# A change to a kernel

A Trainium2 kernel in Tile. Each change is traced through the code before it is run; then its result is given, and at the end why.

## The inputs

From the reference program:

~~~python
D_MODEL = 1024
BATCH = 1
SEQ = 128
DEPTH = 1
DEC_BATCH = 1
DEC_SEQ = 1024
PAST_LEN = 128
GRID_W = 64
D_RNN = 1024
N_LRU_HEADS = 4
LRU_HEAD_DIM = D_RNN // N_LRU_HEADS
LRU_C = 8.0
CONV_W = 4
CONV_LEFT = 2
CONV_RIGHT = 1
D_FNET = 512
N_FNET_GROUPS = 8
FNET_GROUP_DIM = D_FNET // N_FNET_GROUPS
N_IN = 2 * D_RNN + D_FNET + 2 * D_MODEL
D_FF = ((8 * D_MODEL + 3 * 256 - 1) // (3 * 256)) * 256
EPS = 1e-6
kernel_name = "hybrid_rglru_fnet_diffusion_step"
_drawn_inputs = setup_inputs
def setup_inputs(seed: int = 0) -> dict:
    key = jax.random.key(seed)
    ks = jax.random.split(key, 26)
    f32 = jnp.float32
    nrm = lambda k, s, sc: jax.random.normal(k, s, f32) * sc
    u = jax.random.uniform(ks[15], (DEPTH, 2, D_RNN), f32, minval=0.9, maxval=0.999)
    a0 = u ** (1.0 / LRU_C)
    lru_lambda = jnp.log(a0) - jnp.log1p(-a0)
    return {
        "x_prompt": nrm(ks[0], (BATCH, SEQ, D_MODEL), 1.0),
        "x_sample": nrm(ks[1], (DEC_BATCH, DEC_SEQ, D_MODEL), 1.0),
        "state_lru": nrm(ks[2], (DEC_BATCH, DEPTH, 2, D_RNN), 0.5),
        "c": nrm(ks[3], (DEC_BATCH, D_MODEL), 1.0),
        "c_ctx": nrm(ks[4], (D_MODEL,), 1.0),
        "norm1_g": 1.0 + nrm(ks[5], (DEPTH, D_MODEL), 0.02),
        "norm2_g": 1.0 + nrm(ks[6], (DEPTH, D_MODEL), 0.02),
        "ada_w": nrm(ks[7], (DEPTH, D_MODEL, 6 * D_MODEL), 0.02),
        "ada_b": nrm(ks[8], (DEPTH, 6 * D_MODEL), 0.02),
        "w_in": nrm(ks[9], (DEPTH, D_MODEL, N_IN), D_MODEL ** -0.5),
        "b_in": nrm(ks[10], (DEPTH, N_IN), 0.02),
        "conv_w": nrm(ks[11], (DEPTH, CONV_W, D_RNN), CONV_W ** -0.5),
        "conv_b": nrm(ks[12], (DEPTH, D_RNN), 0.02),
        "lru_wa": nrm(ks[13], (DEPTH, 2, N_LRU_HEADS, LRU_HEAD_DIM, LRU_HEAD_DIM), LRU_HEAD_DIM ** -0.5),
        "lru_ba": nrm(ks[14], (DEPTH, 2, D_RNN), 0.02),
        "lru_wx": nrm(ks[16], (DEPTH, 2, N_LRU_HEADS, LRU_HEAD_DIM, LRU_HEAD_DIM), LRU_HEAD_DIM ** -0.5),
        "lru_bx": nrm(ks[17], (DEPTH, 2, D_RNN), 0.02),
        "lru_lambda": lru_lambda,
        "w_lru_out": nrm(ks[18], (DEPTH, D_RNN, D_MODEL), D_RNN ** -0.5),
        "w_fnet_out": nrm(ks[19], (DEPTH, D_FNET, D_MODEL), D_FNET ** -0.5),
        "w_out": nrm(ks[20], (DEPTH, D_MODEL, D_MODEL), D_MODEL ** -0.5),
        "ffn_w_in": nrm(ks[21], (DEPTH, D_MODEL, 2 * D_FF), D_MODEL ** -0.5),
        "ffn_w_out": nrm(ks[22], (DEPTH, D_FF, D_MODEL), D_FF ** -0.5),
        "final_g": 1.0 + nrm(ks[23], (D_MODEL,), 0.02),
    }
def setup_inputs(seed=0):
    import zlib
    import numpy as np
    out = dict(_drawn_inputs(seed))
    spreads = {}
    factors = {'norm1_g': 4.608, 'norm2_g': 7.801, 'lru_ba': 8.0, 'lru_bx': 7.469, 'final_g': 2.907}
    for name, (base, spread) in spreads.items():
        noise = np.random.default_rng([zlib.crc32(name.encode()), seed]).standard_normal(out[name].shape)
        drawn = base * np.exp(spread * noise) if base else spread * noise
        out[name] = __import__('jax').numpy.asarray(drawn.astype(out[name].dtype))
    for name, factor in factors.items():
        out[name] = (out[name] * factor).astype(out[name].dtype)
    return out
~~~

## The kernel

This version passes the check below. Parts that the changes do not touch are left out, as marked.

~~~python
import math
import sys
from contextlib import ExitStack
import numpy as np
import concourse.bass as bass
import concourse.tile as tile
from concourse import mybir
from concourse._compat import with_exitstack
F32 = mybir.dt.float32
F32R = mybir.dt.float32r
AF = mybir.ActivationFunctionType
ALU = mybir.AluOpType
PSUM = bass.MemoryType.PSUM
DRAM = bass.MemoryType.DRAM
P = 128
D = 1024
KD = D // P
LAT = 1024
CTX = 128
T = LAT + CTX
CH = T // 3
NF = 9 * 64 + CTX
FF = 2816
NJ = FF // P
GRPS = [[0, 1]] + [list(range(s, s + 4)) for s in range(2, NJ, 4)]
EPS = 1e-6
NT = 33
DBG = False
MARGIN = 2.0
_VECS = [("n1g", 8), ("n2g", 8), ("fg", 8), ("b_in", 36), ("cw", 32), ("cb", 8), ("ba", 16), ("bx", 16),
         ("lam", 16), ("st", 16), ("ada_b", 48), ("c", 16)]
VOFF, NV = {}, 0
for _n, _w in _VECS:
    VOFF[_n] = NV
    NV += _w
def v3(ap):
    return ap.rearrange("p (c n) -> p c n", c=3)
class Step:
    def __init__(self, t, pe, post=None, pieces=(), pre=None, before=None, quiet=False):
        self.t, self.pe, self.post, self.pieces, self.pre, self.before = t, pe, post, list(pieces), pre, before
        self.quiet = quiet
        self.cap = 3 - max(1, len(self.pieces))
@with_exitstack
def kernel_body(ctx: ExitStack, tc: tile.TileContext, xT, vecs, cbc, bfb, ada1, ada2, w_in, w_xf, gatew,
                         w_lru, w_fnet, w_out, w_uv, w_ff, w_ff2, dftc, dftx, identd, y_out, st_out):
    nc = tc.nc
    nc_v, nc_a, nc_p, nc_t, nc_s = nc.vector, nc.scalar, nc.gpsimd, nc.tensor, nc.sync
    cst = ctx.enter_context(tc.tile_pool(name="cst", bufs=1))
    wraw = ctx.enter_context(tc.tile_pool(name="wraw", bufs=3))
    whl = ctx.enter_context(tc.tile_pool(name="whl", bufs=3))
    lp = ctx.enter_context(tc.tile_pool(name="lp", bufs=4))
    tp = ctx.enter_context(tc.tile_pool(name="tp", bufs=NT))
    sm = ctx.enter_context(tc.tile_pool(name="sm", bufs=2))
    psz = ctx.enter_context(tc.tile_pool(name="psz", bufs=2, space=PSUM))
    psa = ctx.enter_context(tc.tile_pool(name="psa", bufs=2, space=PSUM))
    dr = ctx.enter_context(tc.tile_pool(name="dr", bufs=1, space=DRAM))
    ctx.enter_context(tc.manual_schedule())
    held = []
    def live():
        held[:] = [t for t in held if sys.getrefcount(t) > 3]
        return len(held)
    def TT(name, dt=F32, shape=(P, T)):
        t = tp.tile(list(shape), dt, name=name, tag="T")
        held.append(t)
        return t
    def LL(name, shape=(P, T)):
        return lp.tile(list(shape), F32, name=name, tag="L")
    def Z(name="z"):
        return psz.tile([P, 3, 512], F32, name=name, tag="z")
    def A(name="a"):
        return psa.tile([P, 512], F32, name=name, tag="a")
    gelu_d = dr.tile([KD, P, T], F32, name="gelu_d")
    p_d = dr.tile([KD, P, T], F32, name="p_d")
    sga_d = dr.tile([KD, P, T], F32, name="sga_d")
    sgb_d = dr.tile([KD, P, T], F32, name="sgb_d")
    gbob_d = dr.tile([KD, P, T], F32, name="gbob_d")
    vec = cst.tile([P, NV], F32, name="vec")
    nc_s.dma_start(vec[:], vecs)
    ident = cst.tile([P, P], F32, name="ident")
    nc_s.dma_start(ident[:], identd)
    adaw = {}
    def ada_load(q):
        adaw[q] = []
        for k in range(0, KD, 2):
            t = TT(f"ada{q}_{k}", shape=(P, 2, 512))
            nc_s.dma_start(t[:], ada1[q, k // 2])
            adaw[q].append(t)
# ... lines 88 to 93 left out
    def V(name, i=0, n=1):
        return vec[:, VOFF[name] + i:VOFF[name] + i + n]
    ones = cst.tile([P, P], F32, name="ones")
    nc_v.memset(ones, 1.0)
    omean = cst.tile([P, 2], F32, name="omean")
    nc_v.memset(omean, 1.0 / D)
    epst = cst.tile([P, 1], F32, name="epst")
    nc_v.memset(epst, EPS)
    stt = cst.tile([P, 16], F32, name="stt")
    s1 = cst.tile([P, 2, 8], F32, name="s1")
    b1 = cst.tile([P, 2, 8], F32, name="b1")
    mod1 = cst.tile([P, 2, 2, 2], F32, name="mod1")
    mods = cst.tile([P, 4, 2, 8], F32, name="mods")
    s2 = cst.tile([P, 2, 8], F32, name="s2")
    spn = cst.tile([P, 16], F32, name="spn")
    spp = cst.tile([P, 16], F32, name="spp")
    csil = cst.tile([P, 16], F32, name="csil")
# ... lines 111 to 113 left out
    state = {"dma": 0, "prep": 0}
    raws, hls = {}, {}
    def piece_dma(i):
        src = pieces[i]
        r = wraw.tile([P, 1024], F32, name="wr", tag="wr")
        nc_s.dma_start(r[:], src)
        raws[i] = r
    cost = {"A": 0.0, "D": 0.0}
    def piece_prep(i):
        r = raws.pop(i)
        h = whl.tile([P, 2, 1024], F32R, name="hl", tag="hl")
        nc_a.copy(h[:, 0], r)
        (nc_p if i in on_pool else nc_v).tensor_sub(h[:, 1], r, h[:, 0].bitcast(F32))
        hls[i] = h
        cost["A"] += 1.1
        cost["D"] += 1.25
    def advance(dma_to, prep_to):
        prep_to = min(prep_to, len(pieces))
        dma_to = min(dma_to, len(pieces))
        while state["prep"] < prep_to:
            if state["dma"] <= state["prep"]:
                piece_dma(state["dma"])
                state["dma"] += 1
            piece_prep(state["prep"])
            state["prep"] += 1
        while state["dma"] < dma_to:
            piece_dma(state["dma"])
            state["dma"] += 1
    def mm3(ps, hl, wk, ks, xhi, xlo, first, last):
        for k in ks:
            whi = hl[:, 0, wk(k) * P:(wk(k) + 1) * P]
            wlo = hl[:, 1, wk(k) * P:(wk(k) + 1) * P]
            passes = ((whi, xhi[k]), (whi, xlo[k]), (wlo, xhi[k]))
            for i, (w, xx) in enumerate(passes):
                for c in range(3):
                    nc_t.matmul(ps[:, c, :CH], w, xx[:, c * CH:(c + 1) * CH],
                                start=(k == first and i == 0), stop=(k == last and i == 2))
    def split(src, hi, lo, eng=None):
        (eng or nc_v.tensor_copy)(hi, src)
        nc_v.tensor_sub(lo, src, hi.bitcast(F32))
    def stat_sum(acc, lo, hi):
        n = (hi - lo) // P
        st = A("st")
        for t in range(n):
            nc_t.matmul(st[:, 2 * t:2 * t + 2], acc[:, lo + t * P:lo + t * P + P], omean[:], start=True, stop=True)
        r = sm.tile([P, 18], F32, name="r", tag="r")
        nc_a.activation(r[:, :2 * n], st[:, :2 * n], AF.Sqrt, bias=epst[:])
        rr = sm.tile([P, 18], F32, name="rr", tag="rr")
        nc_v.reciprocal(rr[:, :2 * n], r[:, :2 * n])
        return rr
    def stat_bcast(rr, dst):
        for t, o in enumerate(dst):
            dg = sm.tile([P, P], F32, name="dg", tag="dg", bufs=4)
            if t % 3 == 2:
                nc_a.mul(dg, ident, rr[:, 2 * t:2 * t + 1])
            else:
                nc_v.tensor_scalar(dg, ident, rr[:, 2 * t:2 * t + 1], None, op0=ALU.mult)
            nc_t.matmul(o, ones[:], dg[:], start=True, stop=True)
    acc = LL("acc")
    nc_a.activation(acc, x[0], AF.Square)
    for k in range(1, KD):
        sq = LL("sq")
        nc_a.activation(sq, x[k], AF.Square)
        nc_v.tensor_add(acc, acc, sq)
    def softplus():
        sp = LL("sp", (P, 144))
        lam = V("lam", 0, 16)
        nl = sp[:, 0:16]
        nc_v.tensor_scalar(nl, lam, -1.0, None, op0=ALU.mult)
        na = sp[:, 16:32]
        nc_v.tensor_tensor(na, nl, lam, op=ALU.min)
        ey = sp[:, 32:48]
        nc_a.activation(ey, na, AF.Exp)
        e2 = sp[:, 48:64]
        nc_v.tensor_scalar(e2, ey, 2.0, None, op0=ALU.add)
        e2r = sp[:, 64:80]
        nc_v.reciprocal(e2r, e2)
        zz = sp[:, 80:96]
        nc_v.tensor_mul(zz, ey, e2r)
        z2 = sp[:, 96:112]
        nc_v.tensor_mul(z2, zz, zz)
        ser = sp[:, 112:128]
        nc_v.memset(ser, 1.0 / 19.0)
        for n in range(17, 0, -2):
            nc_v.tensor_mul(ser, ser, z2)
            nc_v.tensor_scalar(ser, ser, 1.0 / n, None, op0=ALU.add)
        nc_v.tensor_mul(ser, ser, zz)
        pm = sp[:, 128:144]
        nc_v.tensor_scalar(pm, nl, 0.0, None, op0=ALU.max)
        nc_v.scalar_tensor_tensor(spp, ser, 2.0, pm, op0=ALU.mult, op1=ALU.add)
        nc_v.tensor_scalar(spn, spp, -8.0, None, op0=ALU.mult)
        nc_v.tensor_scalar(spp, spp, 8.0, None, op0=ALU.mult)
    hhi, hlo = [None] * KD, [None] * KD
    def ada_quarter(q):
        ps = A("adaps")
        for k in range(KD):
            nc_t.matmul(ps[:2, :], csil[:, 2 * k:2 * k + 2], adaw[q][k // 2][:, k % 2, :],
                        start=(k == 0), stop=(k == KD - 1))
        del adaw[q]
        row = LL("row", (P, 512))
        nc_a.copy(row[:2, :], ps[:2, :])
        return row
    def ada_cols(q, row):
        tr = A("tr")
        for i in range(4):
            nc_t.matmul(tr[:, 2 * i:2 * i + 2], row[:2, i * P:(i + 1) * P], ident[:2, :2], start=True, stop=True)
        trv = tr[:, :8].rearrange("p (s k v) -> p s v k", s=2, k=2)
        ks = slice(2 * q, 2 * q + 2)
        for v in range(2):
            nc_v.tensor_add(b1[:, v, ks], trv[:, 0, v, :], V("ada_b", 2 * q, 2))
            nc_v.scalar_tensor_tensor(s1[:, v, ks], trv[:, 1, v, :], 1.0, V("ada_b", 8 + 2 * q, 2),
                                      op0=ALU.add, op1=ALU.add)
            nc_v.tensor_mul(s1[:, v, ks], s1[:, v, ks], V("n1g", 2 * q, 2))
    def make_h(k):
        nc_a.activation(x[k][:, :LAT], x[k][:, :LAT], AF.Identity, bias=b1[:, 0, k:k + 1], scale=s1[:, 0, k:k + 1])
        nc_a.activation(x[k][:, LAT:], x[k][:, LAT:], AF.Identity, bias=b1[:, 1, k:k + 1], scale=s1[:, 1, k:k + 1])
        hhi[k] = TT(f"hhi{k}", F32R)
        hlo[k] = TT(f"hlo{k}", F32R)
        split(x[k], hhi[k], hlo[k], nc_a.copy)
    bg = []
    def drain(n=0):
        while len(bg) > n:
            bg.pop(0)[0]()
    def zpost_sigmoid_spill(dst, bi):
        def post(ps, m):
            s = TT("sg")
            nc_a.activation(v3(s[:]), ps[:, :, :CH], AF.Sigmoid, bias=V("b_in", bi + m))
            nc_p.dma_start(dst[m], s[:])
            cost["A"] += 1.3
        return post
    def zstep(piece, post, m, hi=None, lo=None, free=False):
        box = {}
        def pe(hl):
            ps = Z()
            box["ps"] = ps
            mm3(ps, hl[0], lambda k: k, range(KD), hi or hhi, lo or hlo, 0, KD - 1)
            if free:
                (hi or hhi).clear()
                (lo or hlo).clear()
        return Step(11.75, pe, lambda: post(box["ps"], m), [piece])
    def yr_post(ps, m):
        s = TT("gel")
        nc_a.activation(v3(s[:]), ps[:, :, :CH], AF.Gelu_apprx_tanh, bias=V("b_in", 8 + m))
        nc_p.dma_start(gelu_d[m], s[:])
        cost["A"] += 1.3
    env = {}
    def ada_dot(w, out):
        for v in range(2):
            nc_v.scalar_tensor_tensor(env["j"], w, 1.0, env["c"][v], op0=ALU.mult, op1=ALU.mult,
                                      accum_out=out[:, v:v + 1])
    def ada_tail_load(part2):
        if part2:
            env["h"] = []
            for k in range(6, 8):
                for part in range(2):
                    t = TT(f"adah{k}{part}", shape=(P, 1024))
                    nc_s.dma_start(t[:], ada2[part, k])
                    env["h"].append(t)
            return
        env["c"] = [TT(f"cb{v}", shape=(P, 1024)) for v in range(2)]
        for v in range(2):
            nc_s.dma_start(env["c"][v][:], cbc[v:v + 1, :].to_broadcast([P, 1024]))
        env["j"] = TT("junk", shape=(P, 1024))
    def ada_tail(k):
        for part in range(2):
            ada_dot(env["h"].pop(0), mod1[:, part, :, k - 6])
        for v in range(2):
            nc_v.tensor_add(b1[:, v, k:k + 1], mod1[:, 0, v, k - 6:k - 5], V("ada_b", k))
            nc_v.scalar_tensor_tensor(s1[:, v, k:k + 1], mod1[:, 1, v, k - 6:k - 5], 1.0, V("ada_b", 8 + k),
                                      op0=ALU.add, op1=ALU.add)
            nc_v.tensor_mul(s1[:, v, k:k + 1], s1[:, v, k:k + 1], V("n1g", k))
    def ada_tasks():
        def load(n):
            t = LL("adar", (P, 1024))
            nc_s.dma_start(t[:], ada2[2 + n // 8, n % 8])
            env[n] = t
        def start():
            load(0)
            load(1)
        def dot(n):
            if n + 2 < 32:
                load(n + 2)
            ada_dot(env[n], mods[:, n // 8, :, n % 8])
            del env[n]
# ... lines 298 to 330 left out
    def gate_steps(b):
# ... lines 332 to 334 left out
        for g in range(4):
            def pe(hl, g=g):
                ps = Z()
                box["ps"] = ps
                if g == 0:
                    box["hl"] = hl[0]
                mm3(ps, box["hl"], lambda k, g=g: 2 * g + k - 2 * hd, (2 * hd, 2 * hd + 1), xchi, xclo,
                    2 * hd, 2 * hd + 1)
            def post(g=g):
                t = TT(f"g{b}_{g}")
                d = g // 2
                nc_a.activation(v3(t[:]), box["ps"][:, :, :CH], AF.Sigmoid,
                                bias=V("ba" if g % 2 == 0 else "bx", 8 * d + b))
                box["g", g] = t
                cost["A"] += 1.3
                if g == 3:
                    bg.extend(lru_tasks(b, box))
                    if b % 2 == 1:
                        for q in (b - 1, b):
                            del xchi[q], xclo[q]
# ... lines 355 to 359 left out
        a, sq = [None, None], [None, None]
        e = {}
        def f_load():
            e["gel"] = LL("gelr")
            nc_s.dma_start(e["gel"][:], gelu_d[b])
        def f_exp(d):
            a[d] = TT(f"a{b}{d}")
            nc_a.activation(a[d], r[d], AF.Exp, scale=spn[:, 8 * d + b:8 * d + b + 1])
        def f_tanh(d):
            nc_a.activation(r[d], r[d], AF.Tanh, scale=spp[:, 8 * d + b:8 * d + b + 1])
        def f_ix(d):
            nc_v.tensor_mul(gi[d], gi[d], xc[b])
        def f_sq(d):
            sq[d] = TT(f"sq{b}{d}")
            nc_a.activation(sq[d], a[d], AF.Square)
        def f_m2(d):
            nc_v.scalar_tensor_tensor(r[d], sq[d], 1.0, r[d], op0=ALU.add, op1=ALU.mult)
        def f_sqrt(d):
            nc_a.activation(r[d], r[d], AF.Sqrt)
# ... lines 379 to 386 left out
                def rv(t, lo, hi):
                    return t[:, lo:hi][:, ::-1]
# ... lines 389 to 393 left out
        def f_rec():
            nc_v.tensor_add(sq[0], sq[0], sq[1])
# ... lines 396 to 412 left out
    F = {}
# ... lines 414 to 421 left out
    def xf_step(hf):
        box = {}
        def pe(hl):
            zs = [Z(), Z()]
            box["zs"] = zs
            for t in range(9):
                ps = zs[t // 6][:, (t % 6) // 2, (t % 2) * 256:(t % 2) * 256 + 256]
                for k in range(KD):
                    hl_k = hl[k // 4]
                    rh = hl_k[:, 0, (k % 4) * 256:(k % 4) * 256 + 256]
                    rl = hl_k[:, 1, (k % 4) * 256:(k % 4) * 256 + 256]
                    def tok(h):
                        if t == 8:
                            return h[:, LAT:]
                        return h[:, t:LAT:8]
                    nc_t.matmul(ps, tok(hhi[k]), rh, start=(k == 0), stop=False)
                    nc_t.matmul(ps, tok(hhi[k]), rl, start=False, stop=False)
                    nc_t.matmul(ps, tok(hlo[k]), rh, start=False, stop=(k == KD - 1))
        def post():
            xs = [TT(f"X{hf}{q}", shape=(P, 4, 256)) for q in range(3)]
            fx["X", hf] = xs
            bias = fx["dx"][:, None, 256 + 256 * hf:512 + 256 * hf]
            for t in range(0, 9, 2):
                n = 2 if t < 8 else 1
                z = box["zs"][t // 6][:, (t % 6) // 2, :n * 256].rearrange("p (a b) -> p a b", a=n)
                nc_v.tensor_add(xs[t // 4][:, t % 4:t % 4 + n, :], z, bias.to_broadcast([P, n, 256]))
            cost["D"] += 3.5
            box.clear()
        return Step(23.5, pe, post, [w_xf[hf, 0], w_xf[hf, 1]], before=xf_before if hf == 0 else None)
    def dft_a(ct):
        def pe(hl):
            X = fx["X", ct // 2]
            c0 = (ct % 2) * P
            u = TT("u", shape=(P, 2, 72, 8))
            uv = u.rearrange("p c n i -> p c i n")
            for q in range(4):
                ps = A()
                for e in range(2):
                    i = 2 * q + e
                    nc_t.matmul(ps[:, e * 144:(e + 1) * 144], X[i // 4][:, i % 4, c0:c0 + P],
                                fx["dc"][:, 0:144], start=True, stop=True)
                pv = ps[:, :288].rearrange("p (e c n) -> p c e n", e=2, c=2)
                nc_a.copy(uv[:, 0, 2 * q:2 * q + 2, :], pv[:, 0])
                nc_v.tensor_copy(uv[:, 1, 2 * q:2 * q + 2, :], pv[:, 1])
            fx["U", ct] = u
            uc = TT("uc", shape=(P, 256))
            ps = A()
            nc_t.matmul(ps[:, :256], X[2][:, 0, c0:c0 + P], fx["dx"][:, 0:256], start=True, stop=True)
            nc_v.tensor_copy(uc, ps[:, :256])
            fx["Uc", ct] = uc
            if ct % 2 == 1:
                del fx["X", ct // 2]
            cost["A"] += 2.0
            cost["D"] += 2.4
        return Step(2.6, pe)
    def dft_b(ct):
        def pe(hl):
            u = fx.pop(("U", ct)).rearrange("p c n i -> p c (n i)")
            va = TT("va", shape=(P, 4, 256))
            vb = TT("vb", shape=(P, 256))
            dc = fx["dc"]
            for q in range(3):
                ps = A()
                n = 2 if q < 2 else 1
                m = P if q < 2 else 64
                for e in range(n):
                    j = 2 * q + e
                    o = ps[:m, e * 256:(e + 1) * 256]
                    nc_t.matmul(o, u[:, 0, P * j:P * j + m], dc[:, 144:400], start=True, stop=False)
                    nc_t.matmul(o, u[:, 1, P * j:P * j + m], dc[:, 400:656], start=False, stop=True)
                if q < 2:
                    (nc_a.copy if q else nc_v.tensor_copy)(va[:, 2 * q:2 * q + 2, :],
                                                           ps[:].rearrange("p (e n) -> p e n", e=2))
                else:
                    nc_v.tensor_copy(vb[:m, :], ps[:m, :256])
            fx["V", ct] = (va, vb)
            cost["A"] += 0.7
            cost["D"] += 1.1
        return Step(4.3, pe)
    def dft_c(ct):
        def pe(hl):
            va, vb = fx.pop(("V", ct))
            uc = fx.pop(("Uc", ct))
            f = TT(f"F{ct}", shape=(P, NF))
            F[ct] = f
            dc = fx["dc"]
            ps = A()
            for e in range(4):
                o = ps[:, e * P:(e + 1) * P]
                nc_t.matmul(o, va[:, e, 0:P], dc[:, 656:784], start=True, stop=False)
                nc_t.matmul(o, va[:, e, P:256], dc[:, 784:912], start=False, stop=True)
            nc_a.copy(f[:, 0:512], ps)
            ps = A()
            o = ps[:, :64]
            nc_t.matmul(o, vb[:64, 0:P], dc[:64, 656:720], start=True, stop=False)
            nc_t.matmul(o, vb[:64, P:256], dc[:64, 784:848], start=False, stop=True)
            o = ps[:, 64:192]
            nc_t.matmul(o, dc[:, 144:272], uc[:, 0:P], start=True, stop=False)
            nc_t.matmul(o, dc[:, 400:528], uc[:, P:256], start=False, stop=True)
            nc_v.tensor_copy(f[:, 512:NF], ps[:, :192])
            cost["A"] += 0.7
            cost["D"] += 0.4
# ... lines 524 to 533 left out
    def load_l(key, src):
        t = LL("ld")
        nc_s.dma_start(t[:], src)
        lbox[key] = t
    def ob_step(m):
        box = {}
        def pe(hl):
            ps = Z()
            box["ps"] = ps
            for k in range(4):
                w = [[hl[0][:, e, (4 * r + k) * P:(4 * r + k + 1) * P] for e in range(2)] for r in range(2)]
                for r, c, lo, n in ((0, 0, 0, 352), (0, 1, 352, 352), (1, 2, 64, 448)):
                    for i, (we, x_) in enumerate(((0, fhi), (0, flo), (1, fhi))):
                        nc_t.matmul(ps[:, c, :n], w[r][we], x_[k][:, lo:lo + n],
                                    start=(k == 0 and i == 0), stop=(k == 3 and i == 2))
        def post():
            g = TT("gbob")
            s = lbox.pop(("sgb", m))
            ps = box["ps"]
            nc_v.tensor_mul(g[:, 0:352], ps[:, 0, :352], s[:, 0:352])
            nc_v.tensor_mul(g[:, 352:576], ps[:, 1, :224], s[:, 352:576])
            nc_v.tensor_mul(g[:, LAT:], ps[:, 1, 224:352], s[:, LAT:])
            def rows(t):
                return t[:, 576:LAT].rearrange("p (r w) -> p r w", w=64)[:, ::-1, :]
            pv = ps[:, 2, :448].rearrange("p (r w) -> p r w", w=64)
            nc_v.tensor_mul(rows(g)[:, :, 63:0:-1], pv[:, :, 1:64], rows(s)[:, :, 63:0:-1])
            nc_v.tensor_mul(rows(g)[:, :, 0:1], pv[:, :, 0:1], rows(s)[:, :, 0:1])
            nc_p.dma_start(gbob_d[m], g[:])
            cost["D"] += 2.2
            if m == KD - 1:
                fhi.clear()
                flo.clear()
        return Step(5.9, pe, post, [w_fnet[m]], pre=lambda: load_l(("sgb", m), sgb_d[m]))
    phi, plo = [None] * KD, [None] * KD
    def p_tasks():
        def f(k):
            t = LL("pl")
            nc_s.dma_start(t[:], p_d[k])
            lbox["p", k] = t
# ... lines 573 to 580 left out
        def __init__(self):
            self.c = [None] * 3
        def __getitem__(self, key):
            c = key[1].start // CH
            return self.c[c]
    mhi, mlo = [Packed() for _ in range(KD)], [Packed() for _ in range(KD)]
    unit = {"a": [None, 3], "b": [None, 3]}
    def unit_new(c):
        u = unit["b" if c == 2 else "a"]
        if u[1] == 3:
            u[0], u[1] = TT("mx", F32R, (P, 3, CH)), 0
        u[1] += 1
        return u[0][:, u[1] - 1, :]
    def oa_post(ps, m):
# ... lines 595 to 598 left out
        for c in range(3):
            sc = s[:, c * CH:(c + 1) * CH]
            mhi[m].c[c] = unit_new(c)
            nc_a.copy(mhi[m].c[c], sc)
# ... lines 603 to 605 left out
        cost["A"] += 1.4
    x2 = [None] * KD
    acc2 = {}
    def resid(dst, ps, gq, m, src, lo, hi):
        e = min(hi, LAT)
        nc_v.scalar_tensor_tensor(dst[:, lo:e], ps[:, :e - lo], mods[:, gq, 0, m:m + 1], src[:, lo:e],
                                  op0=ALU.mult, op1=ALU.add)
        if e < hi:
            nc_v.scalar_tensor_tensor(dst[:, e:hi], ps[:, e - lo:hi - lo], mods[:, gq, 1, m:m + 1], src[:, e:hi],
                                      op0=ALU.mult, op1=ALU.add)
    def resid2(dst, ps, gq, m, src):
        nc_v.scalar_tensor_tensor(dst[:, :768].rearrange("p (c n) -> p c n", c=2), ps[:, 0:2, :CH],
                                  mods[:, gq, 0, m:m + 1], src[:, :768].rearrange("p (c n) -> p c n", c=2),
                                  op0=ALU.mult, op1=ALU.add)
    def accum_sq(m, lo, hi, add, new=None):
        if lo not in acc2:
            if "a" not in acc2:
                acc2["a"] = LL("acc2")
            acc2[lo] = True
            nc_a.activation(acc2["a"][:, lo:hi], x2[m][:, lo:hi], AF.Square)
        else:
            s = (new or LL)("sq2", shape=(P, hi - lo))
            nc_a.activation(s, x2[m][:, lo:hi], AF.Square)
            add(acc2["a"][:, lo:hi], acc2["a"][:, lo:hi], s)
    def mm_chunks(ps, hl, ks, xhi, xlo, cs, bank):
        for k in ks:
            whi = hl[:, 0, k * P:(k + 1) * P]
            wlo = hl[:, 1, k * P:(k + 1) * P]
            for i, (w, xx) in enumerate(((whi, xhi[k]), (whi, xlo[k]), (wlo, xhi[k]))):
                for c in cs:
                    nc_t.matmul(bank(ps, c), w, xx[:, c * CH:(c + 1) * CH],
                                start=(k == 0 and i == 0), stop=(k == KD - 1 and i == 2))
    def wo_step(m, second):
        box = {}
        def pe(hl):
            if not second:
                box["ps"] = Z()
                mm_chunks(box["ps"], hl[0], range(KD), mhi, mlo, (0, 1), lambda ps, c: ps[:, c, :CH])
                if m >= 5:
                    lbox["wo", m] = hl[0]
            else:
                box["ps"] = A()
                w = lbox.pop(("wo", m)) if m >= 5 else hl[0]
                mm_chunks(box["ps"], w, range(KD), mhi, mlo, (2,), lambda ps, c: ps[:, :CH])
            if m == (4 if second else KD - 1):
                for k in range(KD):
                    for c in ((2,) if second else (0, 1)):
                        mhi[k].c[c] = mlo[k].c[c] = None
                unit["b" if second else "a"][0] = None
        def post():
            src = lbox.pop(("x", m, second))
            if not second:
                x2[m] = TT(f"x2_{m}")
                resid2(x2[m], box["ps"], 0, m, src)
                accum_sq(m, 0, 768, nc_v.tensor_add)
                cost["D"] += 1.9
                cost["A"] += 0.9
            else:
                nc_v.scalar_tensor_tensor(x2[m][:, 768:LAT], box["ps"][:, :256], mods[:, 0, 0, m:m + 1],
                                          src[:, :256], op0=ALU.mult, op1=ALU.add)
                nc_v.scalar_tensor_tensor(x2[m][:, LAT:], box["ps"][:, 256:CH], mods[:, 0, 1, m:m + 1],
                                          src[:, 256:CH], op0=ALU.mult, op1=ALU.add)
                accum_sq(m, 768, T, nc_p.tensor_add)
                cost["D"] += 0.7
                cost["A"] += 0.6
        def pre():
            n = CH if second else 768
            t = LL("ld", (P, n))
            nc_s.dma_start(t[:], xT[m][:, 768:] if second else xT[m][:, :768])
            lbox["x", m, second] = t
        return Step(3.95 if second else 7.85, pe, post, [] if second and m >= 5 else [w_out[m]], pre=pre)
    h2hi, h2lo = [None] * KD, [None] * KD
    nb = {}
    def norm2_sum(lo, hi):
        nb["rr"] = stat_sum(acc2["a"], lo, hi)
    def norm2_bcast01():
        z = Z("bc")
        nb["bc"] = z
        stat_bcast(nb["rr"], [z[:, t // 3, (t % 3) * P:(t % 3 + 1) * P] for t in range(6)])
    def norm2_bcast2():
        a = A("bc")
        nb["bc"] = a
        stat_bcast(nb["rr"], [a[:, t * P:(t + 1) * P] for t in range(3)])
    def two(ap):
        return ap.rearrange("p (c n) -> p c n", c=2)
    def norm2_tasks01():
        ts = {}
        def f(k):
            h2hi[k] = TT(f"h2hi{k}", F32R)
            h2lo[k] = TT(f"h2lo{k}", F32R)
            ts[k] = LL("n2t", (P, 768))
            nc_v.scalar_tensor_tensor(two(ts[k][:]), two(x2[k][:, :768]), s2[:, 0, k:k + 1],
                                      nb["bc"][:, 0:2, :CH], op0=ALU.mult, op1=ALU.mult)
            nc_a.activation(h2hi[k][:, :768], ts[k], AF.Identity, bias=mods[:, 1, 0, k:k + 1])
        def g(k):
            if k == 0:
                f(0)
            if k + 1 < KD:
                f(k + 1)
            nc_v.scalar_tensor_tensor(h2lo[k][:, :768], ts.pop(k), mods[:, 1, 0, k:k + 1],
                                      h2hi[k][:, :768].bitcast(F32), op0=ALU.add, op1=ALU.subtract)
        return [((lambda k=k: g(k)), 0.9, 2.0) for k in range(KD)]
    def norm2_all2():
        ts = {}
        parts = ((0, 768, LAT), (1, LAT, T))
        def f(k):
            ts[k] = LL("n2t", (P, CH))
            for v, lo, hi in parts:
                o = slice(lo - 768, hi - 768)
                nc_v.scalar_tensor_tensor(ts[k][:, o], x2[k][:, lo:hi], s2[:, v, k:k + 1], nb["bc"][:, o],
                                          op0=ALU.mult, op1=ALU.mult)
                nc_a.activation(h2hi[k][:, lo:hi], ts[k][:, o], AF.Identity, bias=mods[:, 1, v, k:k + 1])
        f(0)
        for k in range(KD):
            if k + 1 < KD:
                f(k + 1)
            t = ts.pop(k)
            for v, lo, hi in parts:
                nc_v.scalar_tensor_tensor(h2lo[k][:, lo:hi], t[:, lo - 768:hi - 768], mods[:, 1, v, k:k + 1],
                                          h2hi[k][:, lo:hi].bitcast(F32), op0=ALU.add, op1=ALU.subtract)
    shi, slo = {}, {}
    fbox = {}
    def u_post(ps, j):
        s = LL("sil")
        nc_a.activation(v3(s[:]), ps[:, :, :CH], AF.Silu)
        fbox["u", j] = s
        cost["A"] += 1.3
    def v_post(ps, j):
        s = fbox["u", j]
        nc_v.tensor_mul(v3(s[:]), ps[:, :, :CH], v3(s[:]))
        cost["D"] += 1.4
    def s_split(j):
        shi[j] = TT("shi", F32R)
        slo[j] = TT("slo", F32R)
        split(fbox.pop(("u", j)), shi[j], slo[j])
        cost["D"] += 2.1
    def fo_step(gi, m, split_after):
        js = GRPS[gi]
        n = len(js)
        per = 8 // n
        box = {}
        def pe(hl):
            ps = Z()
            box["ps"] = ps
            if m % per == 0:
                fbox["w"] = hl[0]
            mm3(ps, fbox["w"], lambda j: (m % per) * n + j - js[0], js, shi, slo, js[0], js[-1])
        def post():
            resid2(x2[m], box["ps"], 3, m, x2[m])
            resid(x2[m], box["ps"][:, 2, :], 3, m, x2[m], 768, T)
            cost["D"] += 1.6
            if m == KD - 1:
                for j in js:
                    del shi[j], slo[j]
                if split_after is not None:
                    s_split(split_after)
        return Step(1.47 * n, pe, post, [w_ff[gi - 1, m // 2] if n == 4 else w_ff2[m // 4]] if m % per == 0 else [])
    SPANS = ((640, T), (0, CH), (CH, 640))
    def last_step(si, ms):
        lo, hi = SPANS[si]
        js = GRPS[-1]
        box = {}
        def pe(hl):
            if hl:
                fbox["w"] = [(t[:, 0], t[:, 1]) for t in hl]
                r = wraw.tile([P, 1024], F32, name="wr", tag="wr")
                nc_s.dma_start(r[:], w_ff[len(GRPS) - 2, 3])
                wh, wl = TT("wh", F32R, (P, 1024)), TT("wl", F32R, (P, 1024))
                split(r, wh, wl, nc_a.copy)
                fbox["w"].append((wh, wl))
            ps = Z()
            box["ps"] = ps
            for b, m in enumerate(ms):
                w = fbox["w"][m // 2]
                for j in js:
                    o = (m % 2) * 4 + j - js[0]
                    whi, wlo = w[0][:, o * P:(o + 1) * P], w[1][:, o * P:(o + 1) * P]
                    for i, (ww, xx) in enumerate(((whi, shi[j]), (whi, slo[j]), (wlo, shi[j]))):
                        nc_t.matmul(ps[:, b, :hi - lo], ww, xx[:, lo:hi], start=(j == js[0] and i == 0),
                                    stop=(j == js[-1] and i == 2))
        def post():
            for b, m in enumerate(ms):
                resid(x2[m], box["ps"][:, b, :], 3, m, x2[m], lo, hi)
                accum_sq(m, lo, hi, nc_p.tensor_add, TT)
        return Step(0.0, pe, post, [w_ff[len(GRPS) - 2, q] for q in range(3)] if si == 0 and ms[0] == 0 else [])
    def final_bcast(si):
        lo, hi = SPANS[si]
        a = A("bc")
        nb["bc"] = a
        stat_bcast(nb["rr"], [a[:, t * P:(t + 1) * P] for t in range((hi - lo) // P)])
    def final_out(si):
        lo, hi = SPANS[si]
        for k in range(KD):
            t = TT("yt", shape=(P, hi - lo))
            nc_v.scalar_tensor_tensor(t, x2[k][:, lo:hi], V("fg", k), nb["bc"][:, :hi - lo], op0=ALU.mult,
                                      op1=ALU.mult)
            nc_s.dma_start(y_out[k][:, lo:hi], t[:])
    steps = []
    for m in range(KD):
        steps.append(zstep(w_in[8 + m], yr_post, m))
    gbp = zpost_sigmoid_spill(sgb_d, 28)
    gap = zpost_sigmoid_spill(sga_d, 20)
    gs = [zstep(w_in[28 + m], gbp, m) for m in range(KD)] + [zstep(w_in[20 + m], gap, m, free=m == KD - 1) for m in range(KD)]
    def g():
        return gs.pop(0)
    steps += [g(), g()]
    for hd in range(4):
        steps.append(zstep(w_in[2 * hd], xr_post, 2 * hd))
        steps.append(zstep(w_in[2 * hd + 1], xr_post, 2 * hd + 1))
        steps.append(g())
        steps.extend(gate_steps(2 * hd))
        steps.append(g())
        steps.extend(gate_steps(2 * hd + 1))
    steps += [g(), g()]
    steps += [xf_step(0), dft_a(0), xf_step(1), dft_b(0), dft_a(1), g(), dft_c(0), dft_b(1), dft_a(2), g(),
              dft_c(1), dft_b(2), dft_a(3), dft_c(2), dft_b(3), g(), dft_c(3)]
    gs[0].before = f_split
    steps += gs
    ob = [ob_step(m) for m in range(KD)]
    ob[0].before = lambda: bg.extend(p_tasks())
    steps += ob
    oa = []
    for m in range(KD):
        s = zstep(w_lru[m], oa_post, m, phi, plo, m == KD - 1)
        s.pre = lambda m=m: (load_l(("sga", m), sga_d[m]), load_l(("gbob", m), gbob_d[m]))
        oa.append(s)
    oa[0].before = drain
    steps += oa
    wo1 = [wo_step(m, False) for m in range(KD)]
    wo1[6].cap, wo1[7].cap = 1, 0
    steps += wo1
    wo2 = [wo_step(m, True) for m in (7, 6, 5, 0, 1, 2, 3, 4)]
    wo2[0].cap, wo2[1].cap = 0, 1
    wo2[1].before = lambda: norm2_sum(0, 768)
    wo2[2].before = lambda: (norm2_bcast01(), bg.extend(norm2_tasks01()))
    for q, n in ((3, 6), (4, 4), (5, 2), (6, 1), (7, 0)):
        wo2[q].before = lambda n=n: drain(n)
    for q in wo2:
        q.quiet = True
    steps += wo2
    uvs = []
    for j in range(NJ):
        uvs.append([zstep(w_uv[j], u_post, j, h2hi, h2lo), zstep(w_uv[NJ + j], v_post, j, h2hi, h2lo)])
    uv0 = {}
    def uv0_pe(hl):
        drain()
        bank = lambda ps, c: ps[:, c, :CH]
        zu, zv = Z(), Z()
        mm_chunks(zu, hl[0], range(0, 4), h2hi, h2lo, (0, 1), bank)
        norm2_sum(768, T)
        mm_chunks(zu, hl[0], range(4, 8), h2hi, h2lo, (0, 1), bank)
        norm2_bcast2()
# ... lines 858 to 862 left out
    def uv0_post():
        zu, zv = uv0.pop("z")
        u_post(zu, 0)
        v_post(zv, 0)
        s_split(0)
# ... lines 868 to 870 left out
    def add_uv(j, defer):
        u, v = uvs[j]
        if not defer:
            p0 = v.post
            v.post = lambda: (p0(), s_split(j))
        steps.extend([u, v])
        done_uv.add(j)
    for gi, js in enumerate(GRPS):
        for j in js:
            if j not in done_uv:
                add_uv(j, False)
        nxt = GRPS[gi + 1][0] if gi + 1 < len(GRPS) else None
        if nxt is not None:
            add_uv(nxt, True)
        if nxt is not None:
            for m in range(KD):
                steps.append(fo_step(gi, m, nxt))
            continue
        for si in range(3):
            ss = [last_step(si, ms) for ms in ((0, 1, 2), (3, 4, 5), (6, 7))]
            if si == 0:
                ss[0].before = acc2.clear
            else:
                ss[1].before = lambda si=si: norm2_sum(*SPANS[si - 1])
                ss[2].before = lambda si=si: final_bcast(si - 1)
                p2 = ss[2].post
                ss[2].post = lambda si=si, p2=p2: (p2(), final_out(si - 1))
            steps += ss
    ends = []
    for s in steps:
        if s in wo2:
            on_pool.update(range(len(pieces), len(pieces) + len(s.pieces)))
        pieces.extend(s.pieces)
        ends.append(len(pieces))
    advance(2, 0)
    ada_load(1)
    ada_tail_load(0)
    ada_load(2)
    ada_tail_load(1)
    advance(3, 0)
    row = ada_quarter(0)
    ada_cols(0, row)
    advance(3, 2)
    rr = stat_sum(acc, 0, T)
    bcz = Z("bc")
    stat_bcast(rr, [bcz[:, t // 3, (t % 3) * P:(t % 3 + 1) * P] for t in range(9)])
    for k in range(KD):
        nc_v.tensor_mul(v3(x[k][:]), v3(x[k][:]), bcz[:, :, :CH])
    make_h(0)
    make_h(1)
    row = ada_quarter(1)
    ada_cols(1, row)
    hl01 = [hls[0], hls[1]]
    zz01 = [None, None]
    def two_blocks(ks):
        for k in ks:
            for q in range(2):
                if zz01[q] is None:
                    zz01[q] = Z()
                mm3(zz01[q], hl01[q], lambda k: k, [k], hhi, hlo, 0, KD - 1)
    for v in range(2):
        nc_a.activation(env["c"][v], env["c"][v], AF.Silu)
    make_h(2)
    make_h(3)
    row = ada_quarter(2)
    two_blocks([0, 1])
    ada_tail(6)
    ada_cols(2, row)
    two_blocks([2, 3])
    make_h(4)
    make_h(5)
    ada_tail(7)
    two_blocks([4, 5])
    make_h(6)
    make_h(7)
    for q in range(2):
        mm3(zz01[q], hl01[q], lambda k: k, [6, 7], hhi, hlo, 0, KD - 1)
    x.clear()
    del hls[0], hls[1], hl01, row
    yr_post(zz01[0], 0)
    yr_post(zz01[1], 1)
    bg.append((softplus, 0, 5.0))
    bg.extend(ada_tasks())
    tP = 0.0
    cost["A"] = cost["D"] = 0.0
    nprev = 0
    for i in range(2, len(steps)):
        s = steps[i]
        if s.before is not None:
            s.before()
        if i + 1 < len(steps) and steps[i + 1].pre is not None and not getattr(steps[i + 1], "pd", False):
            steps[i + 1].pd = True
            steps[i + 1].pre()
        prep_to = ends[i] + s.cap
        advance(prep_to + 2, prep_to)
        hl = [hls[q] for q in range(ends[i] - len(s.pieces), ends[i])]
        s.pe(hl)
        for q in list(hls):
            if q < ends[i]:
                del hls[q]
        del hl
        cost["A"] = max(cost["A"], tP)
        cost["D"] = max(cost["D"], tP)
        tP += s.t
        while bg and ((not s.quiet and max(cost["A"], cost["D"]) < tP - MARGIN) or live() > NT - 4):
            f, ca, cd = bg.pop(0)
            f()
            cost["A"] += ca
            cost["D"] += cd
        cost["A"] = max(cost["A"], tP)
        cost["D"] = max(cost["D"], tP)
        if s.post is not None:
            s.post()
        if DBG:
            print(i, s.t, round(tP), round(cost["A"]), round(cost["D"]), len(bg), live())
        steps[i] = None
    nc_p.dma_start(st_out, stt[:])
    norm2_sum(*SPANS[2])
    final_bcast(2)
    final_out(2)
def _dft(n):
    j = np.arange(n)
    th = 2.0 * np.pi * ((j[:, None] * j[None, :]) % n) / n
    return np.cos(th), -np.sin(th)
def _consts():
    c16, s16 = _dft(16)
    c64, s64 = _dft(64)
    c128, s128 = _dft(128)
    i8 = np.eye(8)
# ... lines 1000 to 1005 left out
    return dftc, dftx, np.eye(P, dtype=np.float32)
def _blocks(w):
    k, n = w.shape
    return w.reshape(k // P, P, n // P, P).transpose(2, 1, 0, 3).reshape(n // P, P, k)
def _cols(v):
    v = np.asarray(v).reshape(-1, P)
    return v.T
def kernel(**inputs):
# ... lines 1014 to 1025 left out
        c2.reshape(2, KD, P).transpose(2, 1, 0).reshape(P, 16)], axis=1)
# ... lines 1027 to 1045 left out
    }
    nc = _bacc.Bacc("TRN2", target_bir_lowering=False, num_devices=1)
    arrays, args = {}, []
    for name, a in arrs.items():
        a = np.ascontiguousarray(a)
        arrays[f"in_{name}_dram"] = a
        args.append(nc.dram_tensor(f"in_{name}_dram", a.shape, _mybir.dt.from_np(a.dtype), kind="ExternalInput").ap())
    for i, shape in enumerate([(KD, P, T), (P, 16)]):
        args.append(nc.dram_tensor(f"out_{i}_dram", shape, F32, kind="ExternalOutput").ap())
# ... lines 1055 to 1058 left out
    y = np.ascontiguousarray(yT.T)
    st = r.results[0]["out_1_dram"].reshape(P, 2, KD).transpose(1, 2, 0).reshape(1, 1, 2, D)
    return (y[LAT:].reshape(1, CTX, D), y[:LAT].reshape(1, LAT, D), np.ascontiguousarray(st))
~~~

## The check

Each version is built for the chip and then run in the instruction-level simulator with its race detector on. The run must end, and the outputs must be finite and agree with the reference within bounds. A version can fail by a data race, a semaphore race, a deadlock, NaN or inf, wrong values, a read of memory that it has not written, or a refusal by the build. The simulator fills memory that was never written with NaN and refuses most reads of bytes that still belong to an earlier tile. Tile gives a tile its slot at its first write; tiles of one tag take their slots in the order in which the code first writes them, while other ready work may be reordered; a deadlock over slots is found when the kernel is built.

## Change 1, to the kernel above

~~~diff
--- before.py
+++ after.py
@@ -665,7 +665,7 @@
                                           src[:, :256], op0=ALU.mult, op1=ALU.add)
                 nc_v.scalar_tensor_tensor(x2[m][:, LAT:], box["ps"][:, 256:CH], mods[:, 0, 1, m:m + 1],
                                           src[:, 256:CH], op0=ALU.mult, op1=ALU.add)
-                accum_sq(m, 768, T, nc_p.tensor_add)
+                accum_sq(m, 768, T, nc_v.tensor_add if m == 4 else nc_p.tensor_add)
                 cost["D"] += 0.7
                 cost["A"] += 0.6
         def pre():
@@ -786,7 +786,7 @@
         def post():
             for b, m in enumerate(ms):
                 resid(x2[m], box["ps"][:, b, :], 3, m, x2[m], lo, hi)
-                accum_sq(m, lo, hi, nc_p.tensor_add, TT)
+                accum_sq(m, lo, hi, nc_v.tensor_add if si == 2 and m > 4 else nc_p.tensor_add, TT)
         return Step(0.0, pe, post, [w_ff[len(GRPS) - 2, q] for q in range(3)] if si == 0 and ms[0] == 0 else [])
     def final_bcast(si):
         lo, hi = SPANS[si]
@@ -837,8 +837,8 @@
     wo2 = [wo_step(m, True) for m in (7, 6, 5, 0, 1, 2, 3, 4)]
     wo2[0].cap, wo2[1].cap = 0, 1
     wo2[1].before = lambda: norm2_sum(0, 768)
-    wo2[2].before = lambda: (norm2_bcast01(), bg.extend(norm2_tasks01()))
-    for q, n in ((3, 6), (4, 4), (5, 2), (6, 1), (7, 0)):
+    wo2[2].before = lambda: (norm2_bcast01(), bg.extend(norm2_tasks01()), drain(6))
+    for q, n in ((3, 4), (4, 3), (5, 2), (6, 1), (7, 0)):
         wo2[q].before = lambda n=n: drain(n)
     for q in wo2:
         q.quiet = True
@@ -892,9 +892,9 @@
                 ss[0].before = acc2.clear
             else:
                 ss[1].before = lambda si=si: norm2_sum(*SPANS[si - 1])
-                ss[2].before = lambda si=si: final_bcast(si - 1)
-                p2 = ss[2].post
-                ss[2].post = lambda si=si, p2=p2: (p2(), final_out(si - 1))
+                p1 = ss[1].pe
+                ss[1].pe = lambda hl, si=si, p1=p1: (p1(hl), final_bcast(si - 1))
+                ss[2].before = lambda si=si: final_out(si - 1)
             steps += ss
     ends = []
     for s in steps:
@@ -914,12 +914,9 @@
     rr = stat_sum(acc, 0, T)
     bcz = Z("bc")
     stat_bcast(rr, [bcz[:, t // 3, (t % 3) * P:(t % 3 + 1) * P] for t in range(9)])
-    for k in range(KD):
-        nc_v.tensor_mul(v3(x[k][:]), v3(x[k][:]), bcz[:, :, :CH])
-    make_h(0)
-    make_h(1)
-    row = ada_quarter(1)
-    ada_cols(1, row)
+    def xn(*ks):
+        for k in ks:
+            nc_v.tensor_mul(v3(x[k][:]), v3(x[k][:]), bcz[:, :, :CH])
     hl01 = [hls[0], hls[1]]
     zz01 = [None, None]
     def two_blocks(ks):
@@ -928,14 +925,23 @@
                 if zz01[q] is None:
                     zz01[q] = Z()
                 mm3(zz01[q], hl01[q], lambda k: k, [k], hhi, hlo, 0, KD - 1)
+    xn(0, 1, 2, 3)
+    make_h(0)
+    xn(4)
+    make_h(1)
+    xn(5)
+    row = ada_quarter(1)
+    ada_cols(1, row)
+    xn(6, 7)
     for v in range(2):
         nc_a.activation(env["c"][v], env["c"][v], AF.Silu)
     make_h(2)
+    row = ada_quarter(2)
     make_h(3)
-    row = ada_quarter(2)
-    two_blocks([0, 1])
+    two_blocks([0])
+    ada_cols(2, row)
+    two_blocks([1])
     ada_tail(6)
-    ada_cols(2, row)
     two_blocks([2, 3])
     make_h(4)
     make_h(5)
@@ -947,6 +953,7 @@
         mm3(zz01[q], hl01[q], lambda k: k, [6, 7], hhi, hlo, 0, KD - 1)
     x.clear()
     del hls[0], hls[1], hl01, row
+    advance(5, 3)
     yr_post(zz01[0], 0)
     yr_post(zz01[1], 1)
     bg.append((softplus, 0, 5.0))
@@ -956,13 +963,13 @@
     nprev = 0
     for i in range(2, len(steps)):
         s = steps[i]
-        if s.before is not None:
-            s.before()
         if i + 1 < len(steps) and steps[i + 1].pre is not None and not getattr(steps[i + 1], "pd", False):
             steps[i + 1].pd = True
             steps[i + 1].pre()
         prep_to = ends[i] + s.cap
         advance(prep_to + 2, prep_to)
+        if s.before is not None:
+            s.before()
         hl = [hls[q] for q in range(ends[i] - len(s.pieces), ends[i])]
         s.pe(hl)
         for q in list(hls):
~~~

### Trace

1. The diff, hunk by hunk:
 - `wo_step.post`: for m == 4 the add into `acc2["a"][:, 768:1152]` moves from Pool to Vector.
 - `last_step.post`: for si == 2 and m > 4 the add into `acc2["a"][:, 384:640]` moves to Vector.
 - `wo2[2].before` gains `drain(6)`; the later drains become 4, 3, 2, 1, 0. This touches tag "L" (`n2t`) and tag "T" (`h2hi`, `h2lo`).
 - `final_bcast` moves to the end of `ss[1].pe`, and `final_out` to `ss[2].before`. Tag "a" and the `yt` tiles of tag "T".
 - Startup: `xn` splits the eight multiplies by `bcz`; `ada_quarter(2)` and `ada_cols(2, row)` move earlier.
 - `advance(5, 3)` comes before the two `yr_post` calls. Tags "wr" and "hl", 3 slots each.
 - Main loop: `s.before()` now runs after `steps[i + 1].pre()` and after `advance`.

2. Engine of the two adds. Is Vector legal, and is the order kept? All operands are SBUF F32. The Pool adds before it and the Vector add touch the same tracked tile `acc2["a"]`, so the tracker orders them. The later reader is `stat_sum`, through the same tile. No fault here.

3. `advance(5, 3)`. On entry dma = 3 and prep = 2. Piece 2 is prepped, then pieces 3 and 4 are loaded, so "wr" carries 2, 3, 4. For "hl", pieces 0 and 1 had their last readers in the `mm3` calls just above, and piece 2 takes the third slot. Trip i = 2 has ends = 3 and cap = 2, hence `advance(7, 5)`: preps 3 and 4 take the slots of 0 and 1. Three slots suffice.

4. Startup order. `make_h(0)` needs x[0] normalised and column 0 of `b1` and `s1`. `xn(0, 1, 2, 3)` and the earlier `ada_cols(0, row)` write these. `make_h(2)` and `make_h(3)` follow `ada_cols(1, row)`; `make_h(4)` and `make_h(5)` follow `ada_cols(2, row)`. `xn(6, 7)` precedes `make_h(6)`. `bcz` is last read in `xn(6, 7)`, before `two_blocks([0])` takes both "z" slots. Each moved read has its writer in front.

5. End phase. `final_bcast(si - 1)` runs after `norm2_sum`, which is in `ss[1].before`, so `nb["rr"]` exists. `final_out(si - 1)` follows in `ss[2].before` and reads that "a" tile. Span si - 1 of `x2` is complete by then, since all three steps of span si - 1 have posted. The order is sound.

6. Main loop. Which `before` functions take slots that a `pre` also takes? `load_l` and the `pre` of `wo_step` take tag "L", and `lp` has `bufs=4`. A `pre` placed in front of a `before` adds one or two live "L" tiles during that `before`. `oa[0].before = drain` would have four live "L" tiles (sga and gbob for m = 0 and 1) if any p task remained. The bodies of `p_tasks` are partly left out, so that place is not judged. `f_split` is left out too.

7. The wo2 phase is fully printed. Its order is m = 7, 6, 5, 0, 1, 2, 3, 4. Each step's `pre` writes one "L" tile, `t = LL("ld", (P, n))`, and its `post` is that tile's last reader. `acc2["a"] = LL("acc2")` is live through the whole phase: each `accum_sq(m, 768, T, ...)` touches it, and `norm2_sum(768, T)` in `uv0_pe` reads it.

8. The earlier version at these steps, to fix the count:
 - In trip wo2[2] no norm2 task ran by a drain.
 - In trip wo2[3], `drain(6)` ran before the `pre` of wo2[4]. Live "L": acc2 and x(0, True), so 2.
 - `g(0)` calls `f(0)` and then `f(1)`, which write `ts[0]` and `ts[1]`. The total is 4, exactly `bufs=4`.
 - `h2lo[0]` then reads `ts[0]` and frees it, and `g(1)` writes `ts[2]`: again 4.
 - Afterwards the `pre` of m = 1 gives acc2, x0, x1, ts: 4. In the post x0 is read before `sq2` is written: 4. The old order fits with nothing spare.

9. The new trip wo2[2] (m = 5). The `pre` of m = 5 ran in trip wo2[1], so x(5, True) is live until wo2[2].post. Now `steps[i + 1].pre()` runs first and writes x(0, True), live until wo2[3].post. Then `s.before()` runs `norm2_bcast01()`, extends `bg` by 8 tasks, and calls `drain(6)`, which pops `g(0)` and `g(1)` if `bg` was empty. If older tasks stood in `bg`, the list would still be cut to 6 from the front, so `g(0)` and `g(1)` run either way. Live "L" before `g(0)`: acc2, x5, x0, so 3. `f(0)` writes `ts[0]`: 4. `f(1)` runs `ts[k] = LL("n2t", (P, 768))` and writes it: a fifth tile for four slots.

10. Can one of the four be freed before that write?
 - `ts[0]`: its last reader is the `h2lo[0]` op on Vector, emitted after the `f(1)` multiply on Vector. The body runs under `tc.manual_schedule()`, which keeps the written order on Vector, so that reader sits behind the write that waits for its slot.
 - x5: its readers are the Vector ops of wo2[2].post, also behind it.
 - x0: its readers are in wo2[3].post, later still.
 - acc2: read and written up to `norm2_sum(768, T)`, later still.
 All four holders wait on Vector instructions behind the blocked one.

11. Could the x0 load be put off so that `ts[1]` takes its slot? Tiles of one tag are first written in code order, and the body also runs under `tc.manual_schedule()`. The load's first write comes before those of `ts[0]` and `ts[1]`, so it keeps its slot. The cycle does not depend on timing.

12. Trip wo2[3] would repeat it: acc2, x0 and x1 are live at `drain(4)`, and one `ts` is carried over, so the next `f` makes five. The "hl" tag is not at fault there: with cap 2 on wo2[2], m = 5 plus two prepped pieces make 3.

13. Weighing. The moves at startup, in the end phase and to Vector close. The certain fault is the fifth "L" tile in trip wo2[2], where `pre` now precedes a `before` that drains norm2 tasks. No slot can ever be released, so the cycle over slots should be found when the kernel is built, before any value is computed. The forecast is a deadlock.

Verdict before the run: it deadlocks (chance of passing: 4 in 100).

### Result

The version deadlocked.

~~~text
DeadlockException: Deadlock detected!
Tile n2t_6726 (needed by I-6727, InstTensorScalarPtr from kernel.py::697) is waiting for a slot of tag 'L' of pool 'lp' (bufs=4); all of that tag's slots are held by acc2_6196, ld_6645, ld_6693, n2t_6721.
Tile a_6828 (needed by I-6829, InstMatmult from kernel.py::636) is waiting for a slot of tag 'a' (without tag= or offset=, a tile's tag is its name) of pool 'psa' (bufs=2); all of that tag's slots are held by a_6736, a_6785.
If the tiles on a line above must be live at the same time, raise bufs= for their tag or give some of them another tag.
  line 1062, in kernel: with _tile.TileContext(nc) as tc:
~~~

## Trying a fix

Steps 9 and 10 hold: `n2t_6726` is `ts[1]`; the holders `acc2_6196`, `ld_6645`, `ld_6693`, `n2t_6721` are acc2, x5, x0, `ts[0]`. The "a" line follows from it. Running `before` ahead of `pre` removes x0 there, and x1 in step 12, while `advance` stays first.

~~~diff
--- before.py
+++ after.py
@@ -964,11 +964,11 @@
     for i in range(2, len(steps)):
         s = steps[i]
-        if i + 1 < len(steps) and steps[i + 1].pre is not None and not getattr(steps[i + 1], "pd", False):
-            steps[i + 1].pd = True
-            steps[i + 1].pre()
         prep_to = ends[i] + s.cap
         advance(prep_to + 2, prep_to)
         if s.before is not None:
             s.before()
+        if i + 1 < len(steps) and steps[i + 1].pre is not None and not getattr(steps[i + 1], "pd", False):
+            steps[i + 1].pd = True
+            steps[i + 1].pre()
         hl = [hls[q] for q in range(ends[i] - len(s.pieces), ends[i])]
         s.pe(hl)
~~~

In wo2[2], acc2, x5 and two `ts` tiles make four; one `ts` is carried, so the x0 load makes four again. With `drain(4)`, `drain(3)` and `drain(2)` the peak stays four. Tag "T" reaches about 20, 24, 26 and 28 of 33 there. The remaining risks are the left-out `xf_before` and `f_split` after `advance`, and background tasks shifted by the lower starting cost. A pass is likely. Chance of passing: 84 in 100.

The patched version passed the check.

The pass confirms that loading x0 after `wo2[2].before` leaves four slots enough; the patched version was not run on a chip. It cures the fault and keeps `advance` ahead of `before`, but takes back the earlier `pre`. No run tested the remaining hunks alone. Moving only `drain(6)` behind the post of `wo2[2]`, where x5 is free, would not be enough: with `pre` still ahead of `before`, the five tiles of step 12 would remain in trip `wo2[3]`.

## Why change 1 failed

The deciding rule comes from the message, the stated slot behaviour and `tc.manual_schedule()`: a new tile of a full tag waits for the last use of a holder, and it can never start if every holder's last use has to come behind the waiting write, by its data or by the written order that `tc.manual_schedule()` keeps on each engine. Before the change the first norm2 drain came in trip `wo2[3]`, ahead of that trip's `pre`. "L" then held acc2, one `ld` tile and two `ts` tiles, which is exactly four. After it the first drain came in trip `wo2[2]`, behind that trip's `pre` and ahead of its post, so two `ld` tiles were live and `ts[1]` was a fifth tile.

On a chip. The build stops while the instructions are being ordered, so no program exists and nothing reaches a chip.

The trace in hindsight. The forecast was right. Step 9 decided it, and step 10 gives the reason that no holder is released. Step 11's claim that the x0 load keeps its slot is borne out, since that load is among the holders. Recounting step 8's old order gives 4 at its peak, and step 12's trip `wo2[3]` gives 5. Step 6 left the `oa[0].before = drain` doubt open because `p_tasks` is partly left out. The patched version puts that `pre` behind the drain again, as in the kernel before the change, so its pass does not answer the doubt. The message of the failed build does: `acc2_6196` already holds an "L" slot, and the tiles of one tag are first written in code order, so the "L" tiles at `oa[0]` had all got their slots before it. The second line of the message, on tag "a", was not forecast.

To carry over. When a loop's next-step load is moved ahead of a hook that runs queued tasks, or a drain is pulled into an earlier hook, recount the live tiles of each shared tag at the peak inside that hook, including the two that a task with look-ahead holds at once.
